# A change to a kernel

A Trainium2 kernel in Tile. Each change is traced through the code before it is run; then its result is given, and at the end why.

## The inputs

From the reference program:

~~~python
D_MODEL = 1024
BATCH = 1
SEQ = 2048
DEPTH = 1
DEC_BATCH = 1
DEC_SEQ = 32
PAST_LEN = 128
CHUNK = 64
WINDOW = 128
WINDOW_CHUNKS = WINDOW // CHUNK
N_HEADS = 8
N_KV_HEADS = 2
HEAD_DIM = 64
GROUP = N_HEADS // N_KV_HEADS
ATTN_DIM = N_HEADS * HEAD_DIM
KV_DIM = N_KV_HEADS * HEAD_DIM
CONV_DIM = 512
CONV_WIDTH = 3
PLE_DIM = 256
ROPE_THETA = 10000.0
EPS = 1e-6
NEG = -1e30
SPLIT_SIZES = (ATTN_DIM, KV_DIM, KV_DIM, ATTN_DIM, CONV_DIM, CONV_DIM, CONV_DIM, CONV_DIM, D_MODEL, D_MODEL)
IN_DIM = 2 * ATTN_DIM + 2 * KV_DIM + 4 * CONV_DIM + 2 * D_MODEL
kernel_name = "hybrid_swa_sink_shortconv_stream_step"
_drawn_inputs = setup_inputs
def setup_inputs(seed: int = 0) -> dict:
    key = jax.random.key(seed)
    ks = jax.random.split(key, 20)
    f32 = jnp.float32
    L = min(WINDOW, PAST_LEN)
    nrm = lambda k_, shape, s: jax.random.normal(k_, shape, f32) * s
    return {
        "x_prompt": nrm(ks[0], (BATCH, SEQ, D_MODEL), 1.0),
        "x_sample": nrm(ks[1], (DEC_BATCH, DEC_SEQ, D_MODEL), 1.0),
        "p_prompt": nrm(ks[2], (DEPTH, BATCH, SEQ, PLE_DIM), 1.0),
        "p_sample": nrm(ks[3], (DEPTH, DEC_BATCH, DEC_SEQ, PLE_DIM), 1.0),
        "cache_k": nrm(ks[4], (DEPTH, DEC_BATCH, L, N_KV_HEADS, HEAD_DIM), 1.0),
        "cache_v": nrm(ks[5], (DEPTH, DEC_BATCH, L, N_KV_HEADS, HEAD_DIM), 1.0),
        "state_conv": nrm(ks[6], (DEPTH, DEC_BATCH, CONV_WIDTH - 1, CONV_DIM), 1.0),
        "ln_g": 1.0 + nrm(ks[7], (DEPTH, D_MODEL), 0.05),
        "w_in": nrm(ks[8], (DEPTH, D_MODEL, IN_DIM), D_MODEL ** -0.5),
        "q_norm_g": 1.0 + nrm(ks[9], (DEPTH, HEAD_DIM), 0.05),
        "k_norm_g": 1.0 + nrm(ks[10], (DEPTH, HEAD_DIM), 0.05),
        "sink": nrm(ks[11], (DEPTH, N_HEADS), 0.5),
        "conv_w": nrm(ks[12], (DEPTH, CONV_WIDTH, CONV_DIM), CONV_WIDTH ** -0.5),
        "w_attn_out": nrm(ks[13], (DEPTH, ATTN_DIM, D_MODEL), ATTN_DIM ** -0.5),
        "w_conv_out": nrm(ks[14], (DEPTH, CONV_DIM, D_MODEL), CONV_DIM ** -0.5),
        "w_o": nrm(ks[15], (DEPTH, D_MODEL, D_MODEL), D_MODEL ** -0.5),
        "w_ple_gate": nrm(ks[16], (DEPTH, D_MODEL, D_MODEL), D_MODEL ** -0.5),
        "w_ple_proj": nrm(ks[17], (DEPTH, PLE_DIM, D_MODEL), PLE_DIM ** -0.5),
    }
def setup_inputs(seed=0):
    import zlib
    import numpy as np
    out = dict(_drawn_inputs(seed))
    spreads = {}
    factors = {'q_norm_g': 8.0, 'sink': 64.0}
    for name, (base, spread) in spreads.items():
        noise = np.random.default_rng([zlib.crc32(name.encode()), seed]).standard_normal(out[name].shape)
        drawn = base * np.exp(spread * noise) if base else spread * noise
        out[name] = __import__('jax').numpy.asarray(drawn.astype(out[name].dtype))
    for name, factor in factors.items():
        out[name] = (out[name] * factor).astype(out[name].dtype)
    return out
~~~

## The kernel

This version passes the check below. Parts that the changes do not touch are left out, as marked.

~~~python
from contextlib import ExitStack
import concourse.bass as bass
import concourse.tile as tile
from concourse import mybir
from concourse._compat import with_exitstack
F32 = mybir.dt.float32
F32R = mybir.dt.float32r
AF = mybir.ActivationFunctionType
ALU = mybir.AluOpType
AX = mybir.AxisListType
P = 128
D = 1024
TP = 2048
TS = 32
TT = TP + TS
KT = 8
HALVES = [(0, 512), (1024, 528)]
QM = 528
BLOCKS = [(0, 512), (512, 512), (1024, 528), (1552, 528)]
# ... lines 20 to 26 stand in the diff
AHEAD = 2
KP = 41
FIRST = 6
SECOND = 4
EPS = 1e-6
SCALE = 0.125
UQ, UGA, UC, UM, UY, UO, UPG, UPP = 0, 6, 10, 26, 42, 50, 58, 66
@with_exitstack
def tile_hybrid_stream_step(ctx: ExitStack, tc: tile.TileContext, x, xT, pT, wu, consts, rope, ckT, cv_dup,
                            ck_raw, cv_raw, yT, kpo, vpo, cpo, kso, vso, cso):
    nc = tc.nc
    add, sub, mul = ALU.add, ALU.subtract, ALU.mult
    const = ctx.enter_context(tc.tile_pool(name="const", bufs=1))
    wp = ctx.enter_context(tc.tile_pool(name="wp", bufs=WB))
    tp = ctx.enter_context(tc.tile_pool(name="tp", bufs=14))
    dram = ctx.enter_context(tc.tile_pool(name="dram", bufs=1, space=bass.MemoryType.DRAM))
    psp = ctx.enter_context(tc.tile_pool(name="psp", bufs=8, space=bass.MemoryType.PSUM))
# ... lines 44 to 46 left out
        return psp.tile([P, 512], F32, tag="ps", name=name)
    def tmp(name, dt=F32, cols=W):
        return tp.tile([P, cols], dt, tag="t", name=name)
    def scratch(name, cols=TT):
        return dram.tile([P, cols], F32, tag=name, name=name)
# ... lines 52 to 66 left out
    now, fin, seq, events = [0.0], [0.0], [0], []
    busy = {"V": 0.0, "S": 0.0, "G": 0.0, "Y": 0.0}
    live = {"ps": 0, "P": 0, "ph": 0, "qs": 0, "q": 0, "r": 0, "z": 0, "ga": 0, "tmp": 0, "wf": 0, "k": 0, "kx": 0, "v": 0}
    limit = {"ps": 8, "P": 2, "ph": 1, "qs": 1, "q": 1, "r": 1, "z": 1, "ga": 2, "tmp": 14, "wf": 8, "k": KP, "kx": 20, "v": NV // 2 - 1}
# ... lines 71 to 78 left out
    def cost(key, op, kw):
        if op == "dma_start":
            return 0.9 if kw.get("accum_op") is not None else 0.57 if key == "G" else 0.42
        n = size(kw["out"])
        if key == "T":
            return max(0.109, 0.00044 * n + 0.0064)
        if key == "S":
            return 0.2 + 0.00082 * n + (0.13 if kw.get("accum_out") is not None else 0.0)
        if key == "G":
            return 2.03 if kw.get("op") == ALU.pow else 0.35 + 0.0021 * n
# ... lines 89 to 91 left out
    class Engine:
        def __init__(self, key, engine):
            self.key, self.engine = key, engine
        def __getattr__(self, op):
            f = getattr(self.engine, op)
            def call(**kw):
                us = cost(self.key, op, kw)
                if self.key == "T":
                    now[0] += us
                    end = now[0]
                else:
                    busy[self.key] = end = max(busy[self.key], now[0]) + us
                if op == "dma_start":
                    if wire[0] is None:
                        end += 6.6 if kw.get("accum_op") is not None else 5.2
# ... lines 107 to 109 left out
                fin[0] = max(fin[0], end)
                return f(**kw)
            return call
    eV, eS, eG, eT, eY = [Engine(*x) for x in (("V", nc.vector), ("S", nc.scalar), ("G", nc.gpsimd), ("T", nc.tensor),
                                           ("Y", nc.sync))]
    def at(us, fn, need=None, rank=0):
        events.append((us, rank, seq[0], fn, need or {}))
# ... lines 117 to 120 left out
    def fits(need):
        return all(busy[n] <= now[0] + 0.35 if t == "@" else live[t] + n + (max(banks[0], floor[0]) if t == "ps" else 0) <= limit[t]
# ... lines 123 to 127 left out
    def go(g, us=None, need=None, rank=0):
        def step():
            fin[0] = now[0]
            try:
                need = next(g)
            except StopIteration:
                return
            if need is None:
                at(fin[0] - 0.1, step, None, rank)
            else:
                at(fin[0] + SEM, step, need, rank)
        at(now[0] if us is None else us, step, need, rank)
    def due():
        while True:
            for e in sorted((e for e in events if e[0] <= now[0]), key=order[0]):
                if fits(e[4]):
                    break
# ... lines 145 to 150 left out
    def idle(us=0.1):
        now[0] += us
        due()
    def restart():
        assert not events
        now[0], banks[0], wire[0] = 0.0, 0, None
        for x in (busy, live):
# ... lines 158 to 160 left out
    z_q = dram.tile([P, 6, TT], F32, tag="z_q", name="z_q")
    z_ga = dram.tile([P, 4, TT], F32, tag="z_ga", name="z_ga")
    z_at = dram.tile([P, 4, TT], F32, tag="z_at", name="z_at")
# ... lines 164 to 167 left out
    def split(hi, lo, src):
        nc.scalar.copy(out=hi, in_=src)
        nc.vector.tensor_tensor(out=lo, in0=src, in1=hi.bitcast(F32), op=sub)
    def split_half(hi, lo, src):
        nc.scalar.activation(out=hi, in_=src, func=AF.Copy, scale=0.5)
        nc.vector.scalar_tensor_tensor(out=lo, in0=src, scalar=0.5, in1=hi.bitcast(F32), op0=mul, op1=sub)
# ... lines 174 to 178 left out
    G = len(groups)
# ... lines 180 to 182 left out
    steps.append([(0, 0, 6)])
# ... lines 184 to 212 left out
    for i in range(G):
        steps += [[(0, i, 7)], [(0, i, 5)]]
        steps += [[(0, i + 1, 6)]] if i + 1 < G else [[seconds.pop(0)] for _ in range(2)]
        steps += [[(0, i, 3)], [(0, i, 4)]]
        while begun <= i + AHEAD and begun < G:
            steps += [[(0, begun, p)] for p in ((1,) if begun < FIRST + SECOND else (1, 2))]
            begun += 1
# ... lines 220 to 240 stand in the diff
    for s in steps:
        for s_ in s:
            key = ("s", *s_) if len(s_) == 3 else ("l", *s_[1:3], tile_of(s_[1], s_[3]))
            if key not in worder:
# ... lines 245 to 251 stand in the diff
    WS = {7: 0, 5: 1, 6: 2, 3: 3}
    raw_of, made, used = {}, [], [0]
    raws = [0]
    ahead, raws_ahead = [4], [2]
    def quad(name):
        return wp.tile([P, 4, P], F32, tag="wf", name=name, bufs=8)
    def load_quad(u, s, name):
        t = quad(name)
        nc.sync.dma_start(out=t, in_=wu[u, :, 4 * s:4 * s + 4, :])
        return t
    sums = {}
    def make_sums(g):
        _, _, u1, u2 = groups[g]
        a11, a21, a22, a12 = [load_quad(u, s, f"a{g}_{i}") for i, (u, s) in
                              enumerate(((u1, 0), (u2, 0), (u2, 1), (u1, 1)))]
        sc = quad(f"sc{g}")
        nc.vector.tensor_tensor(out=sc, in0=a11, in1=a21, op=add)
        nc.vector.tensor_tensor(out=a21, in0=a21, in1=a22, op=add)
        nc.vector.tensor_tensor(out=a11, in0=a11, in1=a21, op=add)
        nc.vector.tensor_tensor(out=a12, in0=a12, in1=a11, op=add)
# ... lines 272 to 288 stand in the diff
        if key[0] == "pp":
            return UPP + key[2] // 2, key[2] % 2
        if key[0] == "B" and key[4] not in WS:
            u = key[2] + key[3]
            return {1: (u, 0), 2: (u, 1), 4: (u + 4, 1)}[key[4]]
        return None
    def load_w(i):
        key = worder[i]
        if key[0] == "q":
            return load_quad(key[2], key[3], f"wr{i}")
        if key[0] == "pp":
# ... lines 300 to 302 left out
        _, h, g, p = key
        _, _, u1, u2 = groups[g]
        if p in (1, 2):
            return load_quad(u1, p - 1, f"wr{i}")
        if h == 0:
            if g not in sums:
                make_sums(g)
            return sums[g].pop(p)
# ... lines 311 to 313 left out
        nc.sync.dma_start(out=t, in_=wsum[g][:, WS[p]])
        return t
    quads_of = {}
    def load_second(g, p, name):
# ... lines 318 to 320 left out
        nc.sync.dma_start(out=t, in_=wsum[g][:, WS[3]])
        return t
    def load_set(gs, p, t, i):
# ... lines 324 to 326 left out
        elif len(gs) == 1:
            d[1] = quad(f"wr{i}")
            nc.gpsimd.tensor_tensor(out=d[1][:, 0:2], in0=d[0][:, 0::2], in1=d[0][:, 1::2], op=add)
        elif t == 1:
# ... lines 331 to 333 left out
            for o, v, w in ((d[1][:, 0:2], a[:, 0::2], b[:, 0::2]), (b[:, 0::2], b[:, 0::2], b[:, 1::2]),
                            (d[1][:, 2:4], a[:, 0::2], b[:, 0::2]), (d[3], a[:, 1::2], d[1][:, 2:4])):
                (nc.vector if p == 2 else nc.gpsimd).tensor_tensor(out=o, in0=v, in1=w, op=add)
            del d[0]
        return d[t] if t == 0 else d.pop(t)
    gone = [0]
    def prefetch(upto):
        upto = min(upto, len(worder))
        while len(made) < upto:
            i = len(made)
            while raws[0] < min(i + raws_ahead[0], len(worder)):
                raw_of[raws[0]] = load_w(raws[0])
                raws[0] += 1
            w = wp.tile([P, 2, 4, P], F32R, tag="w", name=f"w{i}")
            n = 2 if worder[i][0] == "l" and worder[i][3] == (3 if len(worder[i][1]) == 2 else 1) else 4
            split(w[:, 0, :n], w[:, 1, :n], raw_of.pop(i)[:, :n])
            made.append(w)
    def next_w(key):
        i = used[0]
        assert worder[i] == key, (worder[i], key)
        used[0] += 1
        prefetch(gone[0] + ahead[0])
        return made[i]
# ... lines 357 to 360 left out
    def row(name, dt=F32):
        return kp.tile([P, QM], dt, tag="k", name=name)
    def xrow(name, dt=F32):
        return xp.tile([P, QM], dt, tag="x", name=name)
    def pair(name, of=row):
        return of(f"{name}_h", F32R), of(f"{name}_l", F32R)
    def x_split(h, p, k, q, src):
        X[p, k] = pair(f"x{h}_{p}_{k}", xrow if p in (3, 4) or (p == 5 and (k >= 2 or h)) else row)
        split(X[p, k][0][:, :q], X[p, k][1][:, :q], src[:, :q])
    def rms_rows(name, q, mean):
        tiles = [(o, min(P, q - o)) for o in range(0, q, P)]
# ... lines 372 to 381 left out
        for i, (o, n) in enumerate(tiles):
            nc.tensor.transpose(out=rps[o // 512][:, o % 512:o % 512 + n], in_=dg[:n, i], identity=ident[:n, :n])
        nc.scalar.copy(out=rb[:, :min(q, 512)], in_=rps[0][:, :min(q, 512)])
        if q > 512:
            nc.scalar.copy(out=rb[:, 512:q], in_=rps[1][:, :q - 512])
        return rb
    def mean_of_tokens(name, t0):
        def mean(tiles, rs):
# ... lines 390 to 392 left out
            for i, (o, n) in enumerate(tiles):
# ... lines 394 to 397 left out
            nc.vector.scalar_tensor_tensor(out=rs[:, :m], in0=ms[:, 0, :m], scalar=EPS, in1=ms[:, 1, :m],
                                           op0=add, op1=add)
# ... lines 400 to 408 left out
    B, T = {}, {}
# ... lines 410 to 498 left out
    def consume(h, g, r, j, t, pss):
        kind, n, _, _ = groups[g]
# ... lines 501 to 597 left out
        ps = s.pop(b) if q in "BDC" else s[b]
# ... lines 599 to 629 left out
        elif groups[gs[0]][0] in ("Cu", "Bg"):
# ... lines 631 to 637 left out
    def run(todo):
# ... lines 639 to 645 left out
        for key in todo:
# ... lines 647 to 653 left out
        for (h, g, _), pss in zip(todo, banks):
# ... lines 655 to 657 left out
            def copy(name):
                t = tmp(f"{name}{h}_{g}")
                for ps, (c0, cn) in zip(pss, subs):
                    nc.scalar.copy(out=t[:, c0:c0 + cn], in_=ps[:, :cn])
                return t
# ... lines 663 to 715 left out
    def hilo0(h, lo, src, key, after=None):
        yield {"@": "S"}
        eS.copy(out=h, in_=src)
# ... lines 719 to 726 left out
        eY.dma_start(out=t[:, :512], in_=pT[k * P:(k + 1) * P, 512 * b:512 * b + 512])
# ... lines 728 to 732 left out
        eY.dma_start(out=raw, in_=wu[UPP + h // 2, :, 4 * (h % 2):4 * (h % 2) + 4, :])
# ... lines 734 to 737 left out
        eY.dma_start(out=cst, in_=consts)
# ... lines 739 to 742 left out
        eY.dma_start(out=v[:, :q0], in_=xT[k * P:(k + 1) * P, j * q0:(j + 1) * q0])
# ... lines 744 to 761 left out
        tiles = [(o, P) for o in range(0, q0, P)]
# ... lines 763 to 782 left out
        eS.copy(out=rb[:, :q0], in_=rps[:, :q0])
# ... lines 784 to 811 left out
        T[k] = xrow(f"T1_{k}")
# ... lines 813 to 831 left out
    def sums0():
# ... lines 833 to 837 left out
        sc = quad("sc0")
# ... lines 839 to 850 left out
        _, h, g, p = worder[i]
        t = quad(f"wr{i}")
        eY.dma_start(out=t, in_=wu[groups[g][2], :, 4 * (p - 1):4 * p, :])
# ... lines 854 to 864 left out
        eS.copy(out=w[:, 0], in_=src)
# ... lines 866 to 885 left out
    def wait0(keys, ps=0):
        n = 0
        while not all(k in have0 for k in keys) or live["ps"] + ps > 8:
# ... lines 889 to 895 left out
    def product0(bn):
        b, n = bn
        live["ps"] += 1
        ps = bank(f"pp{b}_{n}")
        for k in range(2):
            c = (2 * (n % 2) + k) * P
            w = [x[:, c:c + P] for x in wpp[n // 2]]
            for e, (a, r) in enumerate(((0, 0), (0, 1), (1, 0))):
# ... lines 904 to 909 left out
        go(evict0(b, n, ps), now[0] + SEM, {"tmp": 1, "@": "S"}, -1)
    def evict0(b, n, ps):
        t = tmp(f"pp{b}_{n}")
# ... lines 913 to 918 left out
    def step0(todo):
        p = todo[0][2]
        pss = []
        for key in todo:
# ... lines 923 to 927 left out
            pss.append(s["b" if p == 2 else "a"][0])
        i0 = used[0]
        used[0] += len(todo)
        for k in range(4):
            wait0([(p, k)])
            x = X[p, k]
            for j, ps in enumerate(pss):
                wait0([("w", i0 + j)])
                w = made[i0 + j]
                for e, (a, r) in enumerate(((0, 0), (0, 1), (1, 0))):
# ... lines 938 to 940 left out
        for j, key in enumerate(todo):
            free("w")
            early = p == 2 and key[1] >= FIRST
            go(after0(key, pss[j]), now[0] + SEM,
               {"k" if early else "tmp": 1, "@": "S"} if early or p in (1, 6) else {"@": "V"}, -1)
    def after0(key, ps):
        h, g, p = key
        s = st[h, g]
        if p in (1, 6):
            t = s["s1" if p == 1 else "u2"] = tmp(f"s{p}_{g}")
            eS.copy(out=t[:, :q0], in_=ps[:, :q0])
            return
        if g >= FIRST:
            s["s2"] = row(f"s2_0_{g}")
            eS.copy(out=s["s2"][:, :q0], in_=ps[:, :q0])
# ... lines 956 to 959 left out
        t = s.pop("s1")
        eV.tensor_tensor(out=t[:, :q0], in0=ps[:, :q0], in1=t[:, :q0], op=add)
# ... lines 962 to 964 left out
        kind, n = groups[g][:2]
        if kind == "z":
            eG.dma_start(out=z_q[:, n, :q0], in_=t[:, :q0])
        elif kind == "ga":
# ... lines 969 to 972 left out
            eV.scalar_tensor_tensor(out=th[:, :q0], in0=th[:, :q0], scalar=1.0, in1=t[:, :q0], op0=add, op1=mul)
# ... lines 974 to 984 left out
    with tc.manual_schedule():
        warm = row("warm")
# ... lines 987 to 990 left out
        now[0] = 0.9
        free("k")
        due()
        while fill and fill[0][0][0] == 0:
            wait0(fill[0][1])
            if fill and fill[0][0][0] == 0:
                product0(fill.pop(0)[0])
        for todo in steps[:NS - 1]:
            step0(todo)
        while fill:
            wait0(fill[0][1])
            if fill:
                product0(fill.pop(0)[0])
        step0(steps[NS - 1])
        while events or todo_loads:
            idle()
            if not (set(live) - {"w", "tmp", "ps", "k"} and events) and not todo_loads and not events:
                break
    raws[0] = len(made)
    ahead[0] = WB
    gone[0] = used[0]
    at_step = {x: i for i, todo in enumerate(steps) for x in todo}
    refills = {}
    pairs_ = [gs for gs in sets if len(gs) == 2]
    for p, at_ in ((2, (0, G - 1, 2)), (1, (1, pairs_[1], 2, "E")), (6, (1, pairs_[3], 2, "E")), (7, (1, pairs_[5], 2, "E")),
                 (5, (1, pairs_[7], 2, "E")), (3, (1, pairs_[9], 2, "E")), (4, (1, sets[0][1], 6))):
# ... lines 1017 to 1023 stand in the diff
            continue
        if todo[0][:2] == (0, 0) and todo[0][2] in (3, 4):
            make_x(todo[0][2])
        run(todo)
        if todo[0] == (1, G - 1, 6):
            conv_rows(0)
            conv_rows(1)
# ... lines 1031 to 1034 left out
        if todo[0] in sums_at:
            quad_sums(*sums_at[todo[0]])
# ... lines 1037 to 1054 left out
    VH, VL = atile([P, NV, P], "VH"), atile([P, NV, P], "VL")
# ... lines 1056 to 1062 left out
    def sink_attention(name, ng, lhs, krhs, cn, e_out, norm, keys, sk, done, last, lag):
        GG = 2 * ng
        SS = []
        for kv in range(2):
# ... lines 1067 to 1071 left out
            SS.append(s)
        if last:
            free("qs")
        yield {}
        for kv in range(2):
            eS.copy(out=SS[kv][:, :ng, cn:cn + 1], in_=sk[:, kv * ng:(kv + 1) * ng].unsqueeze(2))
# ... lines 1078 to 1102 left out
        fin[0] += lag
# ... lines 1104 to 1106 left out
        for q0 in range(0, len(keys), 512 // w):
            qs = keys[q0:q0 + 512 // w]
            pp = bank(f"PT_{name}_{q0}")
            for i, (ins, kp_, vh, vl) in enumerate(qs):
                for j, src in enumerate(ins):
                    eT.transpose(out=pp[:kp_, i * w + j * P:i * w + (j + 1) * P], in_=src, identity=ident)
# ... lines 1113 to 1116 left out
            while i < len(qs):
                e = i
                while e < len(qs) and qs[e][1] == qs[i][1]:
                    e += 1
                n = qs[i][1]
                parts.append((ph[:n, i * w:e * w], pl[:n, i * w:e * w], pp[:n, i * w:e * w]))
                i = e
            pts += [(ph[:n, i * w:(i + 1) * w], pl[:n, i * w:(i + 1) * w], vh[:n], vl[:n])
                    for i, (_, n, vh, vl) in enumerate(qs)]
        yield {}
        free("P")
        for h, _, src in parts:
            eS.copy(out=h, in_=src)
        yield {}
        for x, (h, lo, src) in enumerate(parts):
            if x:
                yield None
            eV.tensor_tensor(out=lo, in0=src, in1=h.bitcast(F32), op=sub)
# ... lines 1135 to 1149 left out
    def attention(e):
# ... lines 1151 to 1160 left out
        eY.dma_start(out=zq[:, :, :n], in_=z_q[:, 0:4, cols])
        zkv = tmp(f"zkv{b}_{i}", cols=256).rearrange("p (j c) -> p j c", j=2)
        eY.dma_start(out=zkv[:, :, :n], in_=z_q[:, 4:6, cols])
        cs = sm.tile([P, 2, 64], F32, tag="cs", name=f"cs{b}_{i}")
        eY.dma_start(out=cs[:n], in_=rope[cols])
# ... lines 1166 to 1176 left out
        fin[0] = now[0]
# ... lines 1178 to 1187 left out
        fin[0] = max(fin[0], ab_done)
# ... lines 1189 to 1203 left out
        for h, _, src in vs:
# ... lines 1205 to 1217 left out
        for h, lo, src in vs:
            eV.tensor_tensor(out=lo, in0=src, in1=h.bitcast(F32), op=sub)
        fin[0] = busy["V"]
# ... lines 1221 to 1225 left out
        fin[0] = max(pow_done, busy["V"])
# ... lines 1227 to 1251 left out
        qs = sm.tile([P, nch, 2, 4, ch], F32R, tag="qs", name=f"qs{b}_{i}", bufs=1)
        src = pqt.rearrange("p (j a) -> p j a", j=4)[:, :, :n].rearrange("p j (c t) -> p c j t", c=nch)
        half = [(slice(64 * kv, 64 * kv + 64), slice(64 - 64 * kv, 128 - 64 * kv), kv) for kv in range(2)]
        eS.copy(out=kh, in_=pk2)
        for r, _, kv in half:
# ... lines 1257 to 1268 left out
        atile_ = sm.tile([P, 4, P], F32, tag="at", name=f"at{b}_{i}")
# ... lines 1270 to 1289 left out
        def chunk(c):
            m = 8 * b + 2 * i + c
            lo = max(0, 2 - m)
            w0 = (2 * i + c) * 64
            E = sm.tile([P, 2, 2, 194], F32, tag="E", name=f"E{m}")
            Pb = sm.tile([P, 2, 3, 2, 64], F32, tag="P", name=f"P{m}")
# ... lines 1296 to 1326 left out
        while b not in ac_open:
# ... lines 1328 to 1330 left out
    ac_open = {0, 1}
# ... lines 1332 to 1334 left out
    def hilo(scale, h, lo, src, nt, key, release=None):
        h, lo, src = h[:, :nt], lo[:, :nt], src[:, :nt]
# ... lines 1337 to 1357 left out
        eS.copy(out=KSH[:, :, 0:P], in_=kc)
# ... lines 1359 to 1367 left out
    def load_rows(u, name, src, b):
        t0, nt = blk(b)[:2]
        u[name] = (row if name == "tk" else tmp)(f"{name}{b}_{u['n']}")
        eY.dma_start(out=u[name][:, :nt], in_=src[:, t0:t0 + nt])
    units = []
    def unit(b, n, name, ws_, act, loads, done):
        units.append(dict(b=b, n=n, kind=name, name=f"{name}{b}_{n}", w=ws_, act=act, loads=loads, done=done, got=0))
    def put(dst, t, b, then=None):
        t0, nt = blk(b)[:2]
        eY.dma_start(out=dst[:, t0:t0 + nt], in_=t[:, :nt])
# ... lines 1378 to 1381 left out
    def done_yB(u, ps, c0, cn, end):
        tb, b = u["tb"], u["b"]
        eV.scalar_tensor_tensor(out=tb[:, c0:c0 + cn], in0=tb[:, c0:c0 + cn], scalar=1.0, in1=ps[:, :cn],
                               op0=add, op1=mul)
        yield {}
        banks[0] -= 1
        if end:
            go(put(z_t[1][u["n"]], tb, b, drop()))
    def done_pp(u, ps, c0, cn, end):
        eS.mul(out=u["pp"][:, c0:c0 + cn], in_=ps[:, :cn], mul=0.5)
        yield {}
        banks[0] -= 1
        if end:
            go(put(z_pp[u["n"]], u["pp"], u["b"], drop()))
    mT, rT = {}, {}
    F, XB = {}, {}
    def done_yA(u, ps, c0, cn, end):
        b, n, tk = u["b"], u["n"], u["tk"]
        t0, nt = blk(b)[:2]
        eV.scalar_tensor_tensor(out=tk[:, c0:c0 + cn], in0=tk[:, c0:c0 + cn], scalar=1.0, in1=ps[:, :cn],
                               op0=add, op1=mul)
# ... lines 1403 to 1406 left out
        if "tc" in u:
            eV.tensor_tensor(out=tk[:, :nt], in0=tk[:, :nt], in1=u["tc"][:, :nt], op=add)
        else:
            eG.dma_start(out=tk[:, :nt], in_=z_t[1][n][:, t0:t0 + nt], accum_op=add)
# ... lines 1411 to 1413 left out
        F[b // 2, UO, n // 4, b % 2, n % 4] = tk
    def big_x(s, x, scale):
        m = blk(2 * s)[1]
        def wait(ps, k):
            while not all(("XB", s, x, v, k) in have for v in ps):
# ... lines 1419 to 1421 left out
        for p in BO[x]:
            for k in range(4):
                q = [(s, x, i, j, k) for i, j in {1: [(0, 0)], 2: [(1, 0)], 6: [(1, 1), (0, 1)], 4: [(1, 0)]}.get(p, [])]
                while not all(v in F for v in q):
                    yield {}
                yield from wait({6: (1,), 5: (7, 6) if x == UPG else (7, 6, 2), 4: (2, 6)}.get(p, ()), k)
                b11, b12, b21, b22 = [F.get((s, x, i, j, k)) for i in range(2) for j in range(2)]
# ... lines 1429 to 1431 left out
                elif p == 6:
# ... lines 1433 to 1436 left out
                elif p == 7:
                    src = b12
                elif p == 5:
                    src, release = b12, lambda: free("k")
                    neg(src, b11, b22)
                    if x == UO:
                        neg(b21, b11, b21)
                    yield {}
                    if x == UO:
                        free("k")
                elif p == 3:
                    src, release = b22, lambda: free("k")
                elif x == UO:
# ... lines 1450 to 1457 left out
                go(hilo(scale, *XB[s, x, p, k], src, m, ("XB", s, x, p, k), release))
                yield {}
    big = {(s, x, n): {} for s in range(2) for x in (UO, UPG) for n in range(4)}
    def big_done(u, pss):
# ... lines 1462 to 1465 left out
        def copy(t):
            for ps, c0, cn in pss:
                eS.copy(out=t[:, c0:c0 + cn], in_=ps[:, :cn])
            return t
        def combine_(o, t, op):
            for ps, c0, cn in pss:
                eV.tensor_tensor(out=o[:, c0:c0 + cn], in0=t[:, c0:c0 + cn], in1=ps[:, :cn], op=op)
        def drop_banks():
            banks[0] -= len(pss)
        while not all(("e", s, x, n, v) in have for v in BIG_AFTER.get((x, p), ())):
            yield {}
        end = None
# ... lines 1478 to 1485 stand in the diff
            t, c12 = row(f"c21_{name}"), g["c12"]
            g["c21"] = t
            for ps, c0, cn in pss:
                eV.scalar_tensor_tensor(out=t[:, c0:c0 + cn], in0=ps[:, :cn], scalar=-1.0, in1=c12[:, c0:c0 + cn],
                                       op0=mul, op1=sub)
        elif p == 5:
            t = (row if x == UO else tmp)(f"c22_{name}")
            combine_(t, g["c21"], sub)
            end = 1, 1, t, "tmp"
        elif p == 3:
            combine_(g["c12"], g["c12"], add)
            end = 0, 1, g["c12"], "k"
        else:
            combine_(g["c21"], g["c21"], sub)
# ... lines 1500 to 1506 stand in the diff
    def big_end(u, i, j, t, tag):
        s, x, n = u["s"], u["x"], u["n"]
        k = n + 4 * i
        t0, m = blk(2 * s + j)[:2]
        t, cols = t[:, :m], slice(t0, t0 + m)
        if x == UO:
            eG.dma_start(out=t, in_=xT[k * P:(k + 1) * P, cols], accum_op=add)
            yield {}
            eY.dma_start(out=z_r[k][:, cols], in_=t)
            yield {}
            F[s, UPG, i, j, n] = t
# ... lines 1518 to 1520 left out
        while u["got"] > now[0]:
            yield {}
        eV.scalar_tensor_tensor(out=t, in0=t, scalar=1.0, in1=u["pp"][:, :m], op0=add, op1=mul)
        if "rs" in u:
            eV.tensor_tensor(out=t, in0=t, in1=u["rs"][:, :m], op=add)
        yield {}
        free("tmp", 1 + ("rs" in u))
        if "rs" not in u:
            eG.dma_start(out=t, in_=z_r[k][:, cols], accum_op=add)
            yield {}
# ... lines 1531 to 1537 stand in the diff
    def big_unit(s, x, n, p):
        i, j = {1: (0, 0), 2: (0, 0), 7: (1, 1), 5: (1, 1), 3: (0, 1), 6: (1, 0), 4: (1, 0)}[p]
        loads = []
        if x == UPG and p in (5, 3, 2, 4):
            loads = [("pp", z_pp[n + 4 * i])]
            if s and (n == 3 and p in (2, 4) or p == 4):
                loads.append(("rs", z_r[n + 4 * i]))
        units.append(dict(b=2 * s + j, n=n, p=p, x=x, s=s, kind="B", name=f"b{s}{x}_{n}_{p}", w=[("B", s, x, n, p)],
                          act=[()] * 4, loads=loads, got=0))
    def run_big(u):
        s, x, n, p = u["s"], u["x"], u["n"], u["p"]
# ... lines 1549 to 1555 stand in the diff
        if fresh:
            pss = []
            for e, (c0, cn) in enumerate(subs):
                while banks[0] + live["ps"] >= 8:
                    idle()
                banks[0] += 1
                pss.append((bank(f"b{s}{x}_{n}_{p}_{e}"), c0, cn))
# ... lines 1563 to 1568 left out
        for y, (ps, c0, cn) in enumerate(pss):
            for k in range(4):
                while ("XB", s, x, p, k) not in have or w_ready.get(wi, 1e9) > now[0]:
                    idle()
                hi, lo = [v[:, k] for v in W2[wi]]
                xh, xl = XB[s, x, p, k]
                for e, (w, r) in enumerate(((hi, xh), (hi, xl), (lo, xh))):
                    while begin and begin[0][0] <= work[0]:
                        begin.pop(0)[1]()
                    eT.matmul(out=ps[:, :cn], lhsT=w, rhs=r[:, c0:c0 + cn], start=fresh and k == 0 and e == 0,
# ... lines 1579 to 1581 left out
                if n == 3 and y == len(pss) - 1:
                    free("k", 2)
                    free("kx", 2)
        w_over(wk)
        go(big_done(u, pss), now[0] + SEM, BIG_NEED.get((x, p)), -1)
        floor[0] = 2
    def unit_of(kind, b, n):
# ... lines 1589 to 1595 stand in the diff
    for x in plan:
        if x[0] == "B":
            big_unit(*x[1:])
        else:
            unit_of(*x)
    def operand(key):
        return {"yc": lambda b, k: yc[b, k], "p": lambda b, k: prow[b][k], "ac": lambda b, k: acs[b][k]}[key[0]](*key[1:])
    prow = {}
    def split_rows(scale, pr, src, key, b):
        t0, nt = blk(b)[:2]
        t = tmp(f"{key[0]}f{key[1]}_{key[2]}")
        eY.dma_start(out=t[:, :nt], in_=src[:, t0:t0 + nt])
        yield {"k": 2}
        go(hilo(scale, *pr(), t, nt, key, drop()))
# ... lines 1610 to 1615 left out
    def load_p(b):
        for k in range(2):
            go(split_rows(1.0, lambda k=k: p_pair(b, k), pT[k * P:(k + 1) * P], ("p", b, k), b), now[0] + k,
               {"tmp": 1})
    def load_conv(b):
        for c in range(4):
            go(split_rows(0.5, lambda c=c: conv_pair(b, c), z_y[c], ("yc", b, c), b), now[0] + c, {"tmp": 1})
    for b in range(3):
        have.update({("yc", b, c): True for c in range(4)})
    widx = {}
# ... lines 1626 to 1633 stand in the diff
            assert worder[i] == key, (worder[i], key)
            used[0] += 1
            widx[key] = i
        return widx[key]
    def w_over(key):
        widx.pop(key)
        def give():
# ... lines 1641 to 1647 stand in the diff
        eS.copy(out=h, in_=src)
        yield {}
        eV.tensor_tensor(out=lo, in0=src, in1=h.bitcast(F32), op=sub)
        yield {}
        w_ready[i] = now[0]
        room["wf"] += 1
    x_at, load_at = [0], [0]
    LEAD, LOOK = 2, 11
    def next_loads():
        while load_at[0] < min(x_at[0] + LEAD + 1, len(units)):
            u = units[load_at[0]]
            in_k = sum(name == "tk" for name, _ in u["loads"])
            if not fits({"tmp": len(u["loads"]) - in_k, "k": in_k}) or busy["Y"] > now[0] + 0.5:
                break
            for name, src in u["loads"]:
                take({"k" if name == "tk" else "tmp": 1})
                if src is None:
                    u[name] = tmp(f"{name}{u['b']}_{u['n']}")
                else:
                    fin[0] = 0.0
                    load_rows(u, name, src, u["b"])
                    u["got"] = max(u["got"], fin[0])
            u["loaded"] = True
# ... lines 1671 to 1694 stand in the diff
        due()
        for x, u in enumerate(units):
            x_at[0] = x
            b = u["b"]
            subs = blk(b)[2]
            n = len(u["act"])
            while not u.get("loaded"):
                idle()
            if u["kind"] == "B":
                run_big(u)
                continue
            for j, (c0, cn) in enumerate(subs):
                while banks[0] + live["ps"] >= 8:
# ... lines 1708 to 1710 left out
                for i, key in enumerate(u["act"]):
                    wk = u["w"][i // 4]
                    wi = w_of(wk, u)
                    while key not in have or w_ready.get(wi, 1e9) > now[0]:
                        idle()
                    k = i % 4 + (2 * (u["n"] % 2) if wk[0] == "pp" else 0)
                    hi, lo = [v[:, k] for v in W2[wi]]
                    a = operand(key)
                    for e, (w, r) in enumerate(((hi, a[0]), (hi, a[1]), (lo, a[0]))):
                        while begin and begin[0][0] <= work[0]:
                            begin.pop(0)[1]()
# ... lines 1722 to 1727 left out
                go(u["done"](u, ps, c0, cn, j == len(subs) - 1), max(now[0] + SEM, u["got"]), None, -1)
            kind = u["kind"]
            if kind == "pp":
                free("k", 4 if u["n"] == 7 else 0)
            elif u["n"] == (NA[b] if kind == "yA" else range(8))[-1]:
                free("k", 8)
        while events:
            idle(0.5)
    T, t = {}, 0.0
    for u in units:
        T[u["name"]] = t
# ... lines 1739 to 1745 stand in the diff
        begin.append((t, lambda e=e: go(attention(e), None, {"z": 1, "tmp": 2})))
# ... lines 1747 to 1753 stand in the diff
            yield from big_x(s, UPG, 1.0)
    begin.append((T["yA0_4"], lambda: go(big_rows())))
    begin.append((T[f"yA1_{NA[1][0]}"], lambda: go(load_cache(), None, {"tmp": 2})))
    begin.sort(key=lambda x: x[0])
    pump[0] = next_loads
    with tc.manual_schedule():
# ... lines 1760 to 1762 left out
def _units(w_in, w_a, w_b, w_o, w_pg, w_pp):
    import numpy as np
    def unit(w):
        return w.reshape(8, P, P).transpose(1, 0, 2)
    def heads(base):
        return [np.r_[base + 64 * j:base + 64 * j + 64, base + 64 * (4 + j):base + 64 * (4 + j) + 64] for j in range(4)]
    q0, k0, v0, ga0, b0, c0, u0, gc0, ma0, mb0 = 0, 512, 640, 768, 1280, 1792, 2304, 2816, 3328, 4352
    cols = heads(q0) + [np.r_[o:o + P] for o in (k0, v0)] + heads(ga0)
    for c in range(4):
        cols += [np.r_[o + c * P:o + (c + 1) * P] for o in (c0, u0, b0, gc0)]
    cols += [np.r_[o + n * P:o + (n + 1) * P] for o in (ma0, mb0) for n in range(8)]
    us = [unit(w_in[:, c]) for c in cols]
    wy = np.concatenate([w_a[np.concatenate(heads(0))], w_b], axis=0)
    for w in (wy, w_o, w_pg):
        us += [unit(w[:, n * P:(n + 1) * P]) for n in range(8)]
    pp = w_pp.reshape(2, P, 8, P).transpose(1, 2, 0, 3).reshape(P, 2, 8, P)
    us += [pp[:, 0], pp[:, 1]]
    return np.ascontiguousarray(np.stack(us))
def kernel(**inputs):
# ... lines 1782 to 1799 left out
    consts = np.concatenate([
        np.eye(P, dtype=f),
        np.broadcast_to(np.concatenate([a["q_norm_g"][0], a["k_norm_g"][0]])[None], (P, P)),
        a["ln_g"][0].reshape(KT, P).T,
        np.repeat(sink.reshape(4, 2).T, 64, axis=0),
        np.repeat(sink.reshape(2, 4).T, 32, axis=0),
# ... lines 1806 to 1808 left out
    arr = {
        "consts": consts,
        "x": xt,
        "xT": xt.T,
        "pT": pt.T,
        "wu": _units(a["w_in"][0], a["w_attn_out"][0], a["w_conv_out"][0], a["w_o"][0], a["w_ple_gate"][0], a["w_ple_proj"][0]),
# ... lines 1815 to 1823 left out
    for name, v in arr.items():
        v = np.ascontiguousarray(v)
        arrays["in_" + name] = v
        args[name] = nc.dram_tensor("in_" + name, v.shape, mybir.dt.from_np(v.dtype), kind="ExternalInput").ap()
    for name, s in outs.items():
        args[name] = nc.dram_tensor("out_" + name, s, F32, kind="ExternalOutput").ap()
# ... lines 1830 to 1833 left out
    y = np.ascontiguousarray(g["yT"].T)
# ... lines 1835 to 1839 left out
~~~

## The check

Each version is built for the chip and then run in the instruction-level simulator with its race detector on. The run must end, and the outputs must be finite and agree with the reference within bounds. A version can fail by a data race, a semaphore race, a deadlock, NaN or inf, wrong values, a read of memory that it has not written, or a refusal by the build. The simulator fills memory that was never written with NaN and refuses most reads of bytes that still belong to an earlier tile. Tile gives a tile its slot at its first write; tiles of one tag take their slots in the order in which the code first writes them, while other ready work may be reordered; a deadlock over slots is found when the kernel is built.

## Change 1, to the kernel above

~~~diff
--- before.py
+++ after.py
@@ -20,7 +20,7 @@
 T3 = 1536
 TILES = [(P * i, P) for i in range(12)] + [(T3, TS)] + [(T3 + TS + P * i, P) for i in range(4)]
 W = 532
-NV = 10
+NV = 8
 NC = 2 * P + 34
 WB = 5
 WARM = 5
@@ -220,21 +220,25 @@
     steps += [[x] for x in seconds + rest]
     NB = len(BLOCKS)
     BO = {UO: (2, 1, 6, 7, 5, 3, 4), UPG: (1, 6, 7, 5, 3, 2, 4)}
-    NA = {0: (4, 5, 6, 7, 0, 1, 2, 3), 1: (0, 4, 1, 5, 2, 6, 3, 7), 2: (4, 5, 6, 7, 0, 1, 2, 3), 3: (4, 5, 6, 7, 0, 1, 2, 3)}
+    NA = [((4, 5, 6, 7, 0, 1, 2, 3), (0, 4, 1, 5, 2, 6, 3, 7))[b % 2] for b in range(NB)]
     def products_of(s_, x):
         def pairs_of(p, r):
             return [("B", s_, x, n, v) for e in (0, 2) for v in (p, r) for n in (e, e + 1)]
         out = {p: [("B", s_, x, n, p) for n in range(4)] for p in (2, 7, 4)}
-        out[1], out[5] = pairs_of(1, 6), pairs_of(5, 3)
+        out[5] = pairs_of(5, 3)
+        if x == UPG:
+            out[1] = pairs_of(1, 6)
+        else:
+            out.update({p: [("B", s_, x, n, p) for n in range(4)] for p in (1, 6)})
         return [v for p in BO[x] if p in out for v in out[p]]
     plan = [("yB", b, n) for n in range(2) for b in range(3)] + [("yB", 3, n) for n in range(2)]
     plan += [("yB", b, n) for n in range(2, 8) for b in range(4)]
     plan += [("pp", 2, n) for n in range(8)] + [("yA", 0, n) for n in NA[0]]
-    first = products_of(0, UO)
-    plan += first[:4] + [("pp", 3, n) for n in range(8)] + [("yA", 1, n) for n in NA[1]] + first[4:]
+    first, second = products_of(0, UO), products_of(1, UO)
+    plan += first[:8] + [("pp", 3, n) for n in range(8)] + [("yA", 1, n) for n in NA[1]] + first[8:]
     plan += products_of(0, UPG)
-    plan += [("yA", b, n) for n in NA[2] for b in (2, 3)]
-    plan += products_of(1, UO) + products_of(1, UPG)
+    plan += [("yA", 2, n) for n in NA[2]] + second[:8] + [("yA", 3, n) for n in NA[3]] + second[8:]
+    plan += products_of(1, UPG)
     def tile_of(gs, q):
         return "AB GF DE C".split().index(next(x for x in "AB GF DE C".split() if q in x)) if len(gs) == 2 else q == "C"
     worder = []
@@ -245,7 +249,7 @@
                 worder.append(key)
     for kind, b, n, *p in plan:
         key = {"B": (kind, b, n, *p), "yB": ("q", 0, UY + n, 1), "pp": ("pp", b, n // 2),
-               "yA": ("q", min(b, 2), UY + n, 0)}[kind]
+               "yA": ("q", b, UY + n, 0)}[kind]
         if key not in worder:
             worder.append(key)
     wsum = {g: dram.tile([P, 4, 4, P], F32, tag=f"ws{g}", name=f"ws{g}") for g in range(G)}
@@ -272,17 +276,20 @@
         sums[g] = {7: sc, 5: a21, 6: a11, 3: a12, 4: a22}
         for p, i in WS.items():
             nc.gpsimd.dma_start(out=wsum[g][:, i], in_=sums[g][p])
-    quad_sum = {(x, n): dram.tile([P, 4, 4, P], F32, tag=f"qs{x}_{n}", name=f"qs{x}_{n}") for x in (UO, UPG) for n in range(4)}
+    quad_sum = {(x, n): dram.tile([P, 4, 2, 4 * P], F32, tag=f"qs{x}_{n}", name=f"qs{x}_{n}") for x in (UO, UPG) for n in range(4)}
     def quad_sums(x, n):
         t = {}
         for name, u, e in (("a11", n, 0), ("a21", n + 4, 0), ("a22", n + 4, 1), ("a12", n, 1)):
-            t[name] = tmp(f"{name}_{x}_{n}")[:, :512].rearrange("p (a b) -> p a b", a=4)
-            nc.sync.dma_start(out=t[name], in_=wu[x + u, :, 4 * e:4 * e + 4, :])
-        t["sc"] = tmp(f"sc_{x}_{n}")[:, :512].rearrange("p (a b) -> p a b", a=4)
+            t[name] = tmp(f"{name}_{x}_{n}")[:, :512]
+            nc.sync.dma_start(out=t[name].rearrange("p (a b) -> p a b", a=4), in_=wu[x + u, :, 4 * e:4 * e + 4, :])
+        t["sc"] = tmp(f"sc_{x}_{n}")[:, :512]
         for o, v, w in (("sc", "a11", "a21"), ("a21", "a21", "a22"), ("a11", "a11", "a21"), ("a12", "a12", "a11")):
             nc.vector.tensor_tensor(out=t[o], in0=t[v], in1=t[w], op=add)
         for p, o in ((7, "sc"), (5, "a21"), (6, "a11"), (3, "a12")):
-            nc.gpsimd.dma_start(out=quad_sum[x, n][:, WS[p]], in_=t[o])
+            h, lo = tmp(f"qh{p}_{x}_{n}", F32R)[:, :512], t[o].bitcast(F32R)
+            split(h, lo, t[o])
+            nc.gpsimd.dma_start(out=quad_sum[x, n][:, WS[p], 0], in_=h.bitcast(F32))
+            nc.gpsimd.dma_start(out=quad_sum[x, n][:, WS[p], 1], in_=t[o])
     def raw_key(key):
         if key[0] == "q":
             return key[2:]
@@ -1017,7 +1024,7 @@
         refills[at_step[at_]] = p
     after = {at_step[1, pairs_[9], 2, "C"]: sets[0]}
     after.update({at_step[1, sets[i - 1][-1], 5]: sets[i] for i in range(1, len(sets))})
-    sums_at = {(0, 1 + 2 * n + e, 6): (x, n) for n in range(4) for e, x in enumerate((UO, UPG))}
+    sums_at = {(0, 3 + 2 * (n + 4 * e), 6): (x, n) for n in range(4) for e, x in enumerate((UO, UPG))}
     prep = [at_step[0, g, 7] for g in range(7, G)]
     for i, todo in enumerate(steps):
         if i < NS:
@@ -1478,8 +1485,12 @@
         if p == (2 if x == UO else 1):
             g["c11"] = copy((tmp if x == UO else row)(f"c11_{name}"))
         elif p in (1, 2):
+            if x == UO:
+                g["c12"] = copy(row(f"c12_{name}"))
             combine_(g["c11"], g["c11"], add)
             end = 0, 0, g["c11"], "k"
+        elif p == 6 and x == UO:
+            combine_(g["c12"], g["c12"], add)
         elif p == 6:
             g["c12"] = copy(row(f"c12_{name}"))
         elif p == 7:
@@ -1500,7 +1511,7 @@
             end = 1, 0, g["c21"], "k"
         yield {}
         have["e", s, x, n, p] = True
-        if p not in (1, 5):
+        if p != 5 and (p != 1 or x == UO):
             drop_banks()
         if end:
             go(big_end(u, *end), None, None, -1)
@@ -1531,7 +1542,7 @@
         eY.dma_start(out=yT[k * P:(k + 1) * P, cols], in_=t)
         yield {}
         free(tag)
-    BIG_NEED = {(UO, 2): {"tmp": 1}, (UO, 6): {"k": 1}, (UO, 7): {"k": 1}, (UO, 5): {"k": 1},
+    BIG_NEED = {(UO, 2): {"tmp": 1}, (UO, 1): {"k": 1}, (UO, 7): {"k": 1}, (UO, 5): {"k": 1},
                 (UPG, 1): {"k": 1}, (UPG, 6): {"k": 1}, (UPG, 7): {"k": 1}, (UPG, 5): {"tmp": 1}}
     BIG_AFTER = {(UO, 1): (2,), (UO, 6): (1,), (UO, 7): (6,), (UO, 5): (7,), (UO, 3): (5,), (UO, 4): (5,),
                  (UPG, 6): (1,), (UPG, 7): (6,), (UPG, 5): (7,), (UPG, 3): (5,), (UPG, 2): (1,), (UPG, 4): (5,)}
@@ -1549,7 +1560,7 @@
         g = big[s, x, n]
         subs = blk(2 * s)[2]
         floor[0] = 3 * len(subs)
-        fresh = p not in (6, 3)
+        fresh = p != 3 and (p != 6 or x == UO)
         if not fresh:
             while ("e", s, x, n, {6: 1, 3: 5}[p]) not in have:
                 idle()
@@ -1589,7 +1600,7 @@
         if kind == "yB":
             unit(b, n, "yB", [("q", 0, UY + n, 1)], [("yc", b, c) for c in range(4)], [("tb", z_t[1][n])], done_yB)
         elif kind == "yA":
-            unit(b, n, "yA", [("q", min(b, 2), UY + n, 0)], [("ac", b, j) for j in range(4)],
+            unit(b, n, "yA", [("q", b, UY + n, 0)], [("ac", b, j) for j in range(4)],
                  [("tk", z_t[0][n])] + ([("tc", z_t[1][n])] if n in NA[b][-2:] else []), done_yA)
         else:
             unit(b, n, "pp", [("pp", b, n // 2)], [("p", b, k) for k in range(2)], [("pp", None)], done_pp)
@@ -1626,8 +1637,8 @@
     W2 = {i: (made[i][:, 0], made[i][:, 1]) for i in range(used[0], len(made))}
     w_ready = {i: 0.5 for i in W2}
     room = {"w": WB - len(W2), "wf": 8}
-    n_load, to_split, landed = [raws[0]], list(range(len(made), raws[0])), {i: 3.0 for i in range(raws[0])}
-    room["wf"] -= len(to_split)
+    n_load, n_split, landed = [raws[0]], [len(made)], {i: 3.0 for i in range(raws[0])}
+    room["wf"] -= raws[0] - len(made)
     def w_of(key, u):
         if key not in widx:
             i = used[0]
@@ -1641,7 +1652,6 @@
             room["w"] += 1
         at(now[0] + 0.5, give, None, -4)
     def split_w(i):
-        room["w"] -= 1
         w = wp.tile([P, 2, 4, P], F32R, tag="w", name=f"w{i}")
         W2[i] = h, lo = w[:, 0], w[:, 1]
         src = raw_of.pop(i)
@@ -1671,24 +1681,37 @@
             load_at[0] += 1
         while n_load[0] < min(len(worder), used[0] + LOOK) and busy["Y"] < now[0] + 0.5:
             i = n_load[0]
-            key = worder[i]
+            if not raw_key(worder[i]):
+                n_load[0] += 1
+                continue
             fin[0] = 0.0
             if room["wf"] < 1:
                 break
             room["wf"] -= 1
             t = quad(f"wr{i}")
-            if raw_key(key):
-                uu, e = raw_key(key)
-                eY.dma_start(out=t, in_=wu[uu, :, 4 * e:4 * e + 4, :])
-            else:
-                eY.dma_start(out=t, in_=quad_sum[key[2:4]][:, WS[key[4]]])
+            uu, e = raw_key(worder[i])
+            eY.dma_start(out=t, in_=wu[uu, :, 4 * e:4 * e + 4, :])
             raw_of[i] = t
             landed[i] = fin[0] + 0.5
-            to_split.append(i)
             n_load[0] += 1
-        if to_split and landed[to_split[0]] <= now[0] and room["w"] > 0 and busy["S"] < now[0] + (
-                0.3 if to_split[0] > used[0] + 2 else 1.5):
-            go(split_w(to_split.pop(0)))
+        while n_split[0] < len(worder) and room["w"] > 0:
+            i = n_split[0]
+            key = worder[i]
+            if raw_key(key):
+                if landed.get(i, 1e9) > now[0] or busy["S"] >= now[0] + (0.3 if i > used[0] + 2 else 1.5):
+                    break
+                room["w"] -= 1
+                go(split_w(i))
+            else:
+                if busy["Y"] >= now[0] + 0.5:
+                    break
+                room["w"] -= 1
+                w = wp.tile([P, 2, 4, P], F32R, tag="w", name=f"w{i}")
+                W2[i] = w[:, 0], w[:, 1]
+                fin[0] = 0.0
+                eY.dma_start(out=w.bitcast(F32).rearrange("p a b c -> p a (b c)"), in_=quad_sum[key[2:4]][:, WS[key[4]]])
+                w_ready[i] = fin[0] + 0.5
+            n_split[0] += 1
     work = [0.0]
     last_use = {k: x for x, u in enumerate(units) for k in u["w"]}
     def run_units():
@@ -1739,7 +1762,7 @@
         t += 3 * len(u["act"]) * sum(0.00044 * cn + 0.0064 for _, cn in blk(u["b"])[2])
     GAP = 7.0
     begin = []
-    e1, e2 = T[f"yA1_{NA[1][0]}"], T[f"b0{UPG}_0_2"]
+    e1, e2 = T[f"yA1_{NA[1][0]}"], T[f"yA2_{NA[2][0]}"]
     left.update({0: 4, 1: 4, 2: 5, 3: 5})
     for e in range(len(TILES)):
         t = 11 * e if e < 8 else e1 - 30 + (e2 - e1) * (e - 8) / 9
@@ -1747,7 +1770,8 @@
     begin.append((T["yB0_6"], lambda: load_p(2)))
     begin.append((T[f"yA0_{NA[0][4]}"], lambda: load_p(3)))
     begin.append((T["yB0_0"], lambda: load_conv(3)))
-    begin.append((T[f"b0{UPG}_0_2"], lambda: ac_open.update((2, 3))))
+    begin.append((T[f"b0{UPG}_0_2"], lambda: ac_open.add(2)))
+    begin.append((T[f"b1{UO}_0_2"], lambda: ac_open.add(3)))
     def big_rows():
         for s in range(2):
             yield from big_x(s, UO, 0.5)
~~~

### Trace

1. The hunks in order.
 - `NV` goes 10 to 8. It sizes `VH, VL` and sets `"v": NV // 2 - 1`, now 3.
 - `NA` becomes a list. `products_of` lists UO p=1 and p=6 separately. The plan moves `yA1` behind eight UO units, and `yA3` likewise. The `yA` key becomes `("q", b, ...)`.
 - `quad_sum` becomes `[P, 4, 2, 512]` in DRAM and holds hi and lo. `quad_sums` adds four "t" tiles.
 - `sums_at` moves to groups 3, 5, ..., 17.
 - `big_done`, `BIG_NEED` and `fresh` give UO p=6 its own banks, with c12 made at p=1.
 - `to_split` becomes `n_split`. Sum weights are loaded by DMA straight into tag "w".
 - `e2` and the `ac_open` time of block 3 move.

2. V ring. The tiles shrink by 2 * 2 * 128 * 4 = 2048 bytes per partition, and no SBUF tile grows. With 10 the limit was 4 of 5 pairs; with 8 it is 3 of 4 pairs. Does some index assume ten? The lines that index `VH` are left out. The printed size and limit both derive from `NV`, so nothing printed contradicts 8.

3. Plan and operands. `BO[UO] = (2, 1, 6, 7, 5, 3, 4)`, and `out` has 2, 1, 6, 7, 5, 4. With 3 inside `pairs_of(5, 3)`, that gives 28 units. For UPG, 6 sits inside `out[1]`, also 28. `first[:8]` is p=2 n 0..3, then p=1 n 0..3. `big_x` needs `2: [(1, 0)]` and `1: [(0, 0)]`. `done_yA` stores `F[b // 2, UO, n // 4, b % 2, n % 4]`, so both come from b=0, and `yA0` stands before them. `6: [(1, 1), (0, 1)]` needs b=1, and `yA1` stands before `first[8:]`. For s=1 the first eight need b=2 and p=6 needs b=3, which follow in the same order. No product waits on a later unit.

4. Weight order. `worder` is built from the same `plan`, by first appearance. `yA2_4` is `("q", 2, UY+4, 0)` and `yA3_0` is `("q", 3, UY, 0)`; `unit_of` builds the same keys, so `assert worder[i] == key` holds. `last_use` now ends each yA weight at its own unit, which returns the slot sooner. `load_w` and `raw_key` use `key[2:]` only, so the changed b does not alter the data.

5. UO arithmetic. Before, p=6 accumulated onto p=1's banks and c12 was copied from P1+P6. Now p=2 stores c11=P2. p=1 copies c12=P1 and then c11=P2+P1. p=6 starts fresh banks and makes c12=P1+P6. The order of branches matters: for UO, p=6 meets `elif p == 6 and x == UO` before the plain `elif p == 6`; p=1 meets `elif p in (1, 2)`. `BIG_AFTER` keeps 6 after 1 and 7 after 6. The values agree.

6. Banks. `fresh = p != 3 and (p != 6 or x == UO)`, so UO p=1 takes len(subs) banks and drops them, since `p != 5 and (p != 1 or x == UO)` is true. UO p=6 takes and drops its own. UPG p=1 keeps its banks, and p=6 joins and drops them. 5 and 3 are unchanged. The count returns to zero on each path. The first matmul has `start=fresh and k == 0 and e == 0`, so the has_written bits are cleared for UO p=6. In the Trainium skill's PSUM page a `first_mm` clears the bank's bits; each group here has banks of its own, so no other group's sum is lost. UPG already reads P1 in mid-group, which that page allows if synchronised.

7. Rows. `(UO, 1): {"k": 1}` is taken where `row(f"c12_...")` is now written, and the (UO,6) entry is gone, so the count matches the tile. Do four c12 rows held through `pp3` and `yA1` exhaust KP=41? Eight tk rows of b=0, eight of b=1, eight for `ac` 1, four for p 3 and four c12 make 32. XB operands of p=1 and p=2 leave by `free("k", 2)` at n=3 before `yA1`, which before the change held p=1's operands throughout. The total of the rest cannot be formed from the printed lines.

8. `quad_sums`. The four sums are complete before the loop over p. `split(h, lo, t[o])` rounds to h, then writes src - h over t[o] through `lo = t[o].bitcast(F32R)`. That elementwise write covers the same bytes it reads, at the same offsets. sc, a21, a11 and a12 are distinct, and none is read by a later sum. DMA 0 stores h and DMA 1 stores t[o], now the low part, ordered after the write to the same tile. Neither DMA casts, since both sides are F32.

9. "t" slots. Peak before the split is a11, a21, a22, a12, sc = 5. At qh7 a22 is dead, so 5 again suffices; qh5 can use what sc and qh7 release after their DMAs. The smallest need is unchanged, so this adds no slot cycle.

10. `sums_at`. `3 + 2 * (n + 4 * e)` gives 3..9 for UO and 11..17 for UPG. `steps` has single `(0, i + 1, 6)` entries, and G is 21 (42 units in twos; `pairs_[9]` plus a single set). All eight are met, later than group 1, so outside the first manual section as before. All eight (x, n) pairs are written before `quad_sum` is read.

11. Direct load. `w` is [P, 2, 4, 128]; bitcast and rearrange give [P, 2, 512], equal to `quad_sum[...][:, WS[...]]`. Both are F32, so SP may issue it; the Trainium skill's DMA page confines casting, and any float32r destination, to GpSimd. The stored bits were rounded to F32R at the split, so hi and lo arrive as matmul needs them. Does the builder demand an F32R-typed writer for a matmul operand? The Trainium skill does not say.

12. "w" slots. `room["w"]` drops before `go(split_w(i))`, so a pending split already owns a place. A direct w(i+1) may be written before w(i); with at most five outstanding, each first write finds a slot whose last matmul is already issued, because `give` runs after `w_over`. The skipped `n_load` entries take no "wf". `landed.get(i, 1e9)` stops a raw entry that is not loaded. `w_ready` gates each use, and for a split it is set only after `W2[i]`. Real ordering comes from the tracked dependencies, DRAM read after DRAM write included.

13. Attention opening. `e2` is `T["yA2_4"]`, a name in the plan. Block 2 opens at `T[f"b0{UPG}_0_2"]`, before `yA2`. Block 3 opens at `T[f"b1{UO}_0_2"]`, after `yA2` and before `yA3`. Could tile 12, on columns 1536 to 1567 and so in both blocks, wait for 3 while `yA2` waits for it? `left` counts 5 for each block; the loop that chooses b is left out. A count that reaches zero for block 2 needs only 2 opened, which is the reading the printed counts support.

14. Weighing. No printed line leads to a failure. The riskiest new access is the SP load of hi/lo into "w", closed by the tracked write to `quad_sum`, equal shapes and the F32 bitcast. What remains open is the row budget, the typed-writer rule and the unseen V indexing. The forecast is that the version passes.

Verdict before the run: it passes the check (chance of passing: 77 in 100).

### Result

The version passed the check.

## Why change 1 passed

A near version deadlocked:

~~~text
DeadlockException: Deadlock detected!
Tile w364_10601 (needed by I-10602, InstTensorCopy from kernel.py::111) is waiting for a slot of tag 'w' of pool 'wp' (bufs=5); all of that tag's slots are held by w359_10213, w360_10229, w361_10299, w362_10597, w363_10599.
Tile yB3_2_1_10728 (needed by I-10729, InstMatmult from kernel.py::111) is waiting for a slot of tag 'ps' of pool 'psp' (bufs=8); all of that tag's slots are held by pkv0_2_10677, pq0_2_10672, pqt0_0_10529, yB0_2_0_10595, yB1_2_0_10637, yB2_2_0_10665, yB2_2_1_10692, yB3_2_0_10706.
If the tiles on a line above must be live at the same time, raise bufs= for their tag or give some of them another tag.
[cut]
~~~

From that version to this one:

~~~diff
--- before.py
+++ after.py
@@ -287,8 +287,8 @@
             nc.vector.tensor_tensor(out=t[o], in0=t[v], in1=t[w], op=add)
         for p, o in ((7, "sc"), (5, "a21"), (6, "a11"), (3, "a12")):
-            h, lo = tmp(f"qh{p}_{x}_{n}", F32R)[:, :512], tmp(f"ql{p}_{x}_{n}", F32R)[:, :512]
+            h, lo = tmp(f"qh{p}_{x}_{n}", F32R)[:, :512], t[o].bitcast(F32R)
             split(h, lo, t[o])
             nc.gpsimd.dma_start(out=quad_sum[x, n][:, WS[p], 0], in_=h.bitcast(F32))
-            nc.gpsimd.dma_start(out=quad_sum[x, n][:, WS[p], 1], in_=lo.bitcast(F32))
+            nc.gpsimd.dma_start(out=quad_sum[x, n][:, WS[p], 1], in_=t[o])
     def raw_key(key):
         if key[0] == "q":
@@ -1653,5 +1653,4 @@
         at(now[0] + 0.5, give, None, -4)
     def split_w(i):
-        room["w"] -= 1
         w = wp.tile([P, 2, 4, P], F32R, tag="w", name=f"w{i}")
         W2[i] = h, lo = w[:, 0], w[:, 1]
@@ -1702,4 +1701,5 @@
                 if landed.get(i, 1e9) > now[0] or busy["S"] >= now[0] + (0.3 if i > used[0] + 2 else 1.5):
                     break
+                room["w"] -= 1
                 go(split_w(i))
             else:
~~~

The riskiest place is the count of `w` slots. `next_loads` now loops with `while n_split[0] < len(worder) and room["w"] > 0`, so one call can start several weights. `go(split_w(i))` only queues an event, and the generator body runs later. `room["w"] -= 1` therefore has to stand before `go`, as it does here. The loop then sees each promised slot at once, and no sixth tile is started against `bufs=5`.

The near version decremented inside `split_w`. The queued body had changed neither `room["w"]` nor `busy["S"]` when the loop tested them again. Its message fits: w362_10597, w363_10599 and w364_10601 follow one another at once. w359 to w363 hold all five slots, and I-10602, a TensorCopy, waits for a sixth, which is the `eS.copy` of `split_w`. The rest of the cycle is likely this: neither ScalarE, stuck there, nor VectorE, whose subtraction in `split_w` waits for that copy, can reach later reads of PSUM, so the matmul for yB3_2_1 waits for a bank. TensorE then never finishes with w359.

The starting kernel also decremented inside `split_w`. It was protected by `if to_split`, which queued at most one split per call. The rule comes from the code and the message.

On a chip. No chip run of this version is shown, and a pass in the simulator leaves that open.

The trace in hindsight. The forecast was right. Step 12 decided it: the decrement before `go` means that a pending split "already owns a place", and the near version's message shows what happens without it. The recounts hold: 2048 bytes, 28 units, 32 rows, G of 21. The pass settles for the checker the open doubts of step 7 (row budget), step 2 (V indexing) and step 11 (a DMA-written F32R operand through an F32 view). Steps 2, 7, 10 (where the first manual section ends) and 13 (the loop over blocks) leaned on left-out lines, and 13's reading of `left` was a guess.

To carry over. When an `if` that starts one deferred generator becomes a `while` that can start several, check that the slot counter tested by the loop is lowered before the generator is queued, not in its body.
